# A change to a kernel

A Trainium2 kernel in Tile. Each change is traced through the code before it is run; then its result is given, and at the end why.

## The inputs

From the reference program:

~~~python
D_MODEL = 1024
BATCH = 1
SEQ = 1024
DEPTH = 1
DEC_BATCH = 8
DEC_SEQ = 16
PAST_LEN = 1024
CHUNK = 64
SSD_HEADS = 8
SSD_HEAD_DIM = 64
D_SSD = SSD_HEADS * SSD_HEAD_DIM
SSD_GROUPS = 2
D_STATE = 64
SSD_CONV = 4
D_XBC = D_SSD + 2 * SSD_GROUPS * D_STATE
D_SSD_IN = D_SSD + D_XBC + SSD_HEADS
ATTN_HEADS = 8
KV_HEADS = 2
HEAD_DIM = 64
D_ATTN = ATTN_HEADS * HEAD_DIM
D_KV = KV_HEADS * HEAD_DIM
WINDOW = 128
WIN_CHUNKS = WINDOW // CHUNK
D_MIX = D_SSD + D_ATTN
D_IN = D_SSD_IN + D_ATTN + 2 * D_KV
D_FF = 2816
FFN_CONV = 3
EPS = 1e-6
kernel_name = 'hybrid_ssd_swa_streaming_encoder'
~~~

The reference program's inputs, by name, type and shape:

~~~text
x_prompt: float32 [1, 1024, 1024]
x_sample: float32 [8, 16, 1024]
c_prompt: float32 [1, 1024]
c_sample: float32 [8, 1024]
state_ssm: float32 [1, 8, 8, 64, 64]
cache_conv_ssd: float32 [1, 8, 3, 768]
cache_attn_k: float32 [1, 8, 128, 2, 64]
cache_attn_v: float32 [1, 8, 128, 2, 64]
cache_conv_ffn: float32 [1, 8, 2, 5632]
w_ada: float32 [1, 1024, 6144]
b_ada: float32 [1, 6144]
norm_mix: float32 [1, 1024]
w_in: float32 [1, 1024, 2056]
conv_ssd_w: float32 [1, 4, 768]
conv_ssd_b: float32 [1, 768]
dt_bias: float32 [1, 8]
a_log: float32 [1, 8]
d_skip: float32 [1, 8]
ssd_norm: float32 [1, 512]
q_norm: float32 [1, 64]
k_norm: float32 [1, 64]
sinks: float32 [1, 8]
w_out: float32 [1, 1024, 1024]
norm_ffn: float32 [1, 1024]
w_up: float32 [1, 1024, 5632]
conv_ffn_w: float32 [1, 3, 5632]
conv_ffn_b: float32 [1, 5632]
w_down: float32 [1, 2816, 1024]
~~~

## The kernel

This version passes the check below. Parts that the changes do not touch are left out, as marked.

~~~python
from contextlib import ExitStack
import concourse.bass as bass
import concourse.tile as tile
from concourse import mybir
F32 = mybir.dt.float32
F32R = mybir.dt.float32r
BF16 = mybir.dt.bfloat16
AF = mybir.ActivationFunctionType
ALU = mybir.AluOpType
AX = mybir.AxisListType
PSUM = bass.MemoryType.PSUM
DRAM = bass.MemoryType.DRAM
P = 128
NT = 1152
GN = 384
EPS = 1e-6
NF = 22
HT = 576
HC = 288
NE = 6
LA = 3
KD = 11
CST = dict(ident=128, triu=128, btriu=128, strict=128, bstrict=128, sbias=144, bmask=8, ones=32,
           sel=1, expo=24, bada=48, nm=8, nf=8, cw=30, dtb=8, alog=8, dsk=4, ssdn=4, qn=1, kn=1,
           sink=8, sinks=1)
CO = {}
# ... lines 27 to 30 left out
NCST = _o
GB, CB = 3, 4
def body(ctx, tc, d):
    nc = tc.nc
    V, S, G_, T = nc.vector, nc.scalar, nc.gpsimd, nc.tensor
    pool = lambda name, **k: ctx.enter_context(tc.tile_pool(name=name, **k))
    main = pool("main", bufs=1)
    dram = pool("dram", bufs=1, space=DRAM)
    pst, rt = ExitStack(), ExitStack()
    pp = pst.enter_context(tc.tile_pool(name="pp", bufs=4, space=PSUM))
    rp_ = rt.enter_context(tc.tile_pool(name="acts", bufs=1, side="right"))
    x1d = dram.tile([P, 8, NT], F32, name="x1d")
    gd = dram.tile([NF, P, NT], F32, name="gd")
    p1d = dram.tile([NE, P, HT], F32, name="p1d")
    c11d = dram.tile([NE, P, HT], F32, name="c11d")
    lows = {nm: dram.tile([n, P, w], F32, name="low_" + nm)
            for nm, n, w in (("kv", 2, 1056), ("q", 4, 1024), ("f", 10, 1024), ("o", 8, 1024))}
    def R():
        return (rp_.tile([P, 4, GN], F32R, name="Rh", tag="Rh", bufs=6),
                rp_.tile([P, 4, GN], F32R, name="Rl", tag="Rl", bufs=6))
    def rawt():
        return main.tile([P, 1056], F32, name="raw", tag="raw", bufs=5)
    def gps(nm="g"):
        return pp.tile([P, 512], F32, name=nm, tag="g", bufs=GB)
    def cps(nm="c"):
        return pp.tile([P, 512], F32, name=nm, tag="c", bufs=CB)
    def mps(nm="m"):
        return pp.tile([P, 512], F32, name=nm, tag="m", bufs=8 - GB - CB)
    sys_wp = ['q']
    def unit(src, n, k):
        raw = rawt()
        nc.sync.dma_start(out=raw[:, :n], in_=src)
        wh = main.tile([P, 1056], F32R, name="wh", tag="wh", bufs=3)
        wl = main.tile([P, 1056], F32R, name="wl", tag="wl", bufs=3)
        S.copy(wh[:, :n], raw[:, :n])
        nm, g, u = k
        keep = 1 if nm in ("kv", "q") else 0
        if nm in lows and g > keep:
# ... lines 69 to 72 left out
        if nm in lows and g == keep:
# ... lines 74 to 92 left out
    def W(key, ahead=2):
        upto = min(len(units), pos[key] + 1 + ahead)
        while state["n"] < upto:
            k, src, n = units[state["n"]]
            made[k] = unit(src, n, k)
            state["n"] += 1
        return made.pop(key)
    cst = main.tile([P, NCST], F32, name="cst")
    C = {k: cst[:, o:o + n] for k, (o, n) in CO.items()}
    ident = C["ident"]
    mod = main.tile([P, 48, 9], F32, name="mod")
    cs = main.tile([P, 8, 32], F32, name="cs")
    nc.sync.dma_start(out=cs, in_=d["cT"])
    S.activation(cs, cs, AF.Silu)
    A1 = main.tile([P, 8, 9], F32, name="A1")
    A2 = main.tile([P, 8, 9], F32, name="A2")
    sm = lambda shape, tag, bufs=2: main.tile(shape, F32, name=tag, tag=tag, bufs=bufs)
    LATE = {"z", "qT", "xs", "rs", "ss", "sq"}
    fr, lt = ExitStack(), ExitStack()
    lp = lt.enter_context(tc.tile_pool(name="late", bufs=1, side="right"))
    fp = fr.enter_context(tc.tile_pool(name="front", bufs=1))
    ft = lambda shape, tag, bufs=1, dt=F32: (lp if tag in LATE else fp).tile(shape, dt, name=tag, tag=tag, bufs=bufs)
# ... lines 115 to 118 left out
    rstd2 = main.tile([P, 3, 3], F32, name="rstd2")
# ... lines 120 to 122 left out
    def ada_mm(ps, c, k0, n):
        for kt in range(k0, k0 + n):
            raw = rawt()
            nc.sync.dma_start(out=raw[:, :1024], in_=d["w_ada"][c - 2, kt])
            for i in range(4):
                g = 32 * i
                T.matmul(ps[g:g + 32, :256], cs[:, kt, :], raw[:, i * 256:(i + 1) * 256],
                         start=kt == k0, stop=kt == k0 + n - 1, tile_position=(0, g))
    def ada_end(c, ms, ps):
        p2 = ps[:, 256:]
        for i in range(2):
            T.transpose(p2[:, i * P:(i + 1) * P], ms[:, i * P:(i + 1) * P], ident)
        v = p2.rearrange("p (i g r) -> p g i r", i=2, g=4)[:, :, :, 0:9]
        f0 = 8 * c
        V.tensor_tensor(mod[:, f0:f0 + 8, :].rearrange("p (g i) r -> p g i r", i=2), v,
                        C["bada"][:, f0:f0 + 8].rearrange("p (g i) -> p g i", i=2).unsqueeze(3)
                        .broadcast_to([P, 4, 2, 9]), op=ALU.add)
# ... lines 140 to 161 left out
    def ada_part(i):
        c, k = divmod(i, 4)
        ps = gps("ada")
        ada_mm(ps, c, 2 * k, 2)
        if k == 0:
            acc_ms[c] = ft([P, 256], "ms", 1)
            V.tensor_copy(acc_ms[c], ps[:, :256])
        else:
            V.tensor_tensor(acc_ms[c], acc_ms[c], ps[:, :256], op=ALU.add)
        if k == 3:
            ada_end(c, acc_ms[c], ps)
    def scale_rows(A, norm, c0, half):
        s0 = c0 * 4 + 4 * half
        V.scalar_tensor_tensor(A[:, 4 * half:4 * half + 4, :], mod[:, s0:s0 + 4, :], 1.0,
                               norm[:, 4 * half:4 * half + 4].unsqueeze(2).broadcast_to([P, 4, 9]),
                               op0=ALU.add, op1=ALU.mult)
    def sq_sum(ss, src, first, tag="sq", eng=G_):
        if first:
            S.activation(ss, src, AF.Square)
        else:
            sq = ft([P, GN], tag, 2 if tag == "sq" else 3)
            S.activation(sq, src, AF.Square)
            eng.tensor_tensor(ss, ss, sq, op=ALU.add)
    def rstd_of(ss, n, out):
        p2 = mps("rstd")
        for t in range(3):
            T.matmul(p2[:, t:t + 1], ss[:, t * P:(t + 1) * P], C["ones"][:, 0:1], start=True, stop=True)
        V.tensor_scalar(out, p2[:, 0:3], 1.0 / n, EPS, op0=ALU.mult, op1=ALU.add)
        G_.tensor_tensor(out, out, C["expo"][:, :3], op=ALU.pow)
    def replicate(rstd, copy=False):
        rp = mps("replicate")
        for t in range(3):
            T.matmul(rp[:, t * P:(t + 1) * P], rstd[:, t:t + 1].broadcast_to([P, P]), ident,
                     start=True, stop=True)
        if not copy:
            return rp
        rs = ft([P, GN], "rs", 1)
        S.copy(rs, rp[:, :GN])
        return rs
    def modulate(g, src, rstd, A, c0):
        h = [R(), R()]
        for _ in mod_steps(g, src, rstd, A, c0, h):
            pass
        return h
    def mod_steps(g, src, rstd, A, c0, h):
        rp = replicate(rstd, True)
        n = GN if g < 2 else 256
        B = mod[:, 4 * c0:4 * c0 + 8, :]
        for kt in range(8):
# ... lines 211 to 233 left out
            V.scalar_tensor_tensor(hl[:, :n], xs[:, :n], B[:, kt, 0:1], hh[:, :n].bitcast(F32),
                                   op0=ALU.add, op1=ALU.subtract)
            if g == 2 and kt % 4 == 3 and isinstance(src, list):
                eng = (V, G_)[kt // 4]
# ... lines 238 to 245 left out
                S.copy(hv[0][:, :, 256:], xa)
                eng.tensor_tensor(hv[1][:, :, 256:], xa, hv[0][:, :, 256:].bitcast(F32), op=ALU.subtract)
    def s0_stats(g, src=None):
        if src is None:
# ... lines 250 to 263 left out
        return r
    def traced():
        return nc.cur_bb.bb.instructions[-1]
    def mm3(ps, lh, ll, rh, rl, first, last):
        T.matmul(ps, lh, rh, start=first, stop=False)
        T.matmul(ps, ll, rh, start=False, stop=False)
        T.matmul(ps, lh, rl, start=False, stop=last)
    def xk(h, kt):
        a, b = h[kt // 4]
        return a[:, kt % 4, :], b[:, kt % 4, :]
    def gemm_fm(ps, w, h, first=0):
        wh, wl = w
        for i in range(8):
            kt = (i + first) % 8
            xh, xl = xk(h, kt)
            c = slice(kt * P, (kt + 1) * P)
            mm3(ps, wh[:, c], wl[:, c], xh, xl, i == 0, i == 7)
    dts = {}
    def half(grp):
        return slice(64 * grp, 64 * grp + 64)
    def kv_mm(g, h, ps, us, ws=None, ks=range(4)):
        for u in us:
            wh, wl = ws or W(("kv", g, u))
            for t in range(3):
                for k in ks:
                    kt = 4 * u + k
                    xh, xl = xk(h, kt)
                    ts = slice(t * P, (t + 1) * P)
                    cc = slice(264 * k, 264 * k + 264)
                    mm3(ps[t][:, :264], xh[:, ts], xl[:, ts], wh[:, cc], wl[:, cc], kt == 0, kt == 7)
    def s1_kv(g, ps):
# ... lines 295 to 308 left out
        V.tensor_tensor(kv_, kv_, ss.unsqueeze(3).broadcast_to([P, 3, 2, 64]), op=ALU.mult)
        pt = mps("s1_kv")
        for t in range(3):
            T.transpose(pt[:, t * P:(t + 1) * P], kn[:, t, :], ident)
        if g > 0:
            for w in KH + KL:
                G_.tensor_copy(w[:, 0:P], w[:, GN:512].bitcast(F32))
        for i in range(2):
            r, o = half(i), half(1 - i)
            S.activation(KH[i][r, P:], pt[r, :GN], AF.Copy, scale=C["kn"][r])
            V.scalar_tensor_tensor(KL[i][r, P:], pt[r, :GN], C["kn"][r], KH[i][r, P:].bitcast(F32),
                                   op0=ALU.mult, op1=ALU.subtract)
            G_.tensor_copy(KH[i][o, P:], KH[i][r, P:].bitcast(F32))
            G_.tensor_copy(KL[i][o, P:], KL[i][r, P:].bitcast(F32))
# ... lines 323 to 328 left out
    def s1_dt(g, dt, dta):
# ... lines 330 to 332 left out
        D = lambda tag: sm([P, 3, 8], tag, 1)
# ... lines 334 to 336 left out
        V.tensor_tensor(ab, ab, dt, op=ALU.min)
        S.activation(e, ab, AF.Exp)
        V.tensor_scalar(ab, e, 2.0, None, op0=ALU.add)
        V.reciprocal(ab, ab)
        V.tensor_tensor(e, e, ab, op=ALU.mult)
        V.tensor_tensor(s2, e, e, op=ALU.mult)
# ... lines 343 to 345 left out
        V.scalar_tensor_tensor(po, po, 1.0, e, op0=ALU.add, op1=ALU.mult)
        V.tensor_scalar(dt, dt, 0.0, None, op0=ALU.max)
        V.scalar_tensor_tensor(dt, po, 2.0, dt, op0=ALU.mult, op1=ALU.add)
        V.tensor_tensor(dta, dt, aneg.unsqueeze(1).broadcast_to([P, 3, 8]), op=ALU.mult)
# ... lines 350 to 354 left out
        for a, b, m1, m2 in parts:
            T.matmul(pa[:, a:b], C[m1], dtf[:, a:b], start=True, stop=True)
            T.matmul(pa[:, 32 + a:32 + b], C[m2], dtf[:, a:b], start=True, stop=True)
        V.tensor_copy(acs.rearrange("p a b -> p (a b)"), pa[:, 0:24])
        S.activation(de.rearrange("p a b -> p (a b)"), pa[:, 32:56], AF.Exp)
        dts[g] = (dt, dta, acs, de)
    def q_mm(g, h, ps, us, ws=None):
        for u in us:
            wh, wl = ws or W(("q", g, u))
            for t in range(3):
                for k in range(2):
                    kt = 2 * u + k
                    xh, xl = xk(h, kt)
                    ts = slice(t * P, (t + 1) * P)
                    cc = slice(512 * k, 512 * k + 512)
                    mm3(ps[t], xh[:, ts], xl[:, ts], wh[:, cc], wl[:, cc], kt == 0, kt == 7)
    def s1_q(g, ps):
        QQ = [ft([P, 4, GN], tag, dt=F32R) for tag in ("qT", "qU")]
        for t in range(3):
# ... lines 374 to 384 left out
            for j in range(4):
                T.transpose(pt[:, j * P:(j + 1) * P], qn[:, j * P:(j + 1) * P], ident)
            if g == 2 and t == 2:
                qs = ft([P, 512], "qn", 3)
# ... lines 389 to 393 left out
            for i in range(2):
                r, o = half(i), half(1 - i)
                qh, ql = (QQ[i][a, :, t * P:(t + 1) * P] for a in (r, o))
                S.activation(qh, pv[r], AF.Copy, scale=C["qn"][r])
                V.scalar_tensor_tensor(ql, pv[r], C["qn"][r], qh.bitcast(F32), op0=ALU.mult, op1=ALU.subtract)
        return QQ
    def conv(g, f, ps, xbc):
        n = GN if g < 2 else 256
        raw = ft([P, 411], "craw", 2)
# ... lines 403 to 438 left out
    NORM = (G_, V)
    def softmax_tail(negm, tot, sink, n):
        es = sm([P, n], f"es{n}")
        V.tensor_tensor(es, sink, negm, op=ALU.add)
        S.activation(es, es, AF.Exp)
        V.tensor_tensor(tot, tot, es, op=ALU.add)
        V.reciprocal(tot, tot)
        return tot
    def attn_a(g, t, grp, qT):
# ... lines 448 to 457 left out
        for hp in range(2):
            s = cps("attn_s")[:, :2 * nk].rearrange("p (h k) -> p h k", h=2)
            h0 = 4 * grp + 2 * hp
            for i in range(2):
                T.matmul(s[:, i, :], slope[:, h0 + i, :], dist[:, b0:], start=True, stop=False)
                T.matmul(s[:, i, :], qT[grp][:, 2 * hp + i, sl], KH[grp][:, w0:w0 + nk], start=False, stop=False)
                T.matmul(s[:, i, :], qT[grp][:, 2 * hp + i, sl], KL[grp][:, w0:w0 + nk], start=False, stop=True)
            hs = slice(2 * hp, 2 * hp + 2)
            V.tensor_reduce(negm[:, hs], s, axis=AX.X, op=ALU.max)
# ... lines 467 to 474 left out
    def attn_b(a):
        Pv, nkt, _ = a
        PT = ft([P, 2, 512], "PT", 2)
        for kt in range(nkt):
            pt = cps("attn_t")
            for h in range(4):
                T.transpose(pt[:, h * P:(h + 1) * P], Pv[:, h, kt * P:(kt + 1) * P], ident)
            if kt == 0:
                S.copy(PT[:, kt, :], pt)
            else:
                V.tensor_copy(PT[:, kt, :], pt)
        return PT
    def attn_c(t, a, PTs, mix):
        _, nkt, kt0 = a
        sl = slice(t * P, (t + 1) * P)
        o = cps("attn_o")
        for kt in range(nkt):
            for grp in range(2):
                T.matmul(o[64 * grp:64 * grp + 64, :], vT[:, kt0 + kt, 64 * grp:64 * grp + 64], PTs[grp][:, kt, :],
                         start=kt == 0, stop=kt == nkt - 1, tile_position=(0, 64 * grp))
        ov = o.rearrange("p (h q) -> p h q", h=4)
        S.copy(mix[0][:, :, sl], ov)
        V.tensor_tensor(mix[1][:, :, sl], ov, mix[0][:, :, sl].bitcast(F32), op=ALU.subtract)
    def attention(g, qT, mix):
        n = 3 if g < 2 else 2
        a, b = {}, {}
        def A(i):
            if i < 2 * n:
                a[i] = attn_a(g, i // 2, i % 2, qT)
# ... lines 504 to 513 left out
    def attn_sample(qT, mix):
# ... lines 515 to 529 left out
        for b0 in (0, 3, 6):
            nb = min(3, 8 - b0)
            s = cps("attn_sample")[:, :432].rearrange("p (b k) -> p b k", b=3)
            for b in range(b0, b0 + nb):
                for grp in range(2):
                    rows = slice(64 * grp, 64 * grp + 64)
                    T.matmul(s[rows, b - b0, :], qs[rows, 64 * b:64 * b + 64], kcv[rows, b, :],
                             start=True, stop=True, tile_position=(64 * grp, 64 * grp))
            V.scalar_tensor_tensor(Pv[:, b0:b0 + nb, :], s[:, :nb, :], 0.125,
                                   C["sbias"].unsqueeze(1).broadcast_to([P, nb, 144]), op0=ALU.mult, op1=ALU.add)
        negm = sm([P, 8], "negm8", 1)
        sums = sm([P, 8], "sums8", 1)
        V.tensor_reduce(negm, Pv, axis=AX.X, op=ALU.max)
# ... lines 543 to 546 left out
        V.tensor_tensor(Pv, Pv, rinv.unsqueeze(2).broadcast_to([P, 8, 144]), op=ALU.mult)
        PT = ft([P, 2, 512], "PT", 2)
        PTv = PT.rearrange("p a (b r) -> p (a b) r", b=4)
        for half in range(2):
            pt = cps("attn_sample")
            for b in range(4):
                T.transpose(pt[:, b * P:(b + 1) * P], Pv[:, 4 * half + b, 0:128], ident)
            S.copy(PT[:, half, :], pt)
        po = cps("attn_sample")
        Po = ft([P, P], "ys")
        V.tensor_copy(Po.rearrange("p (b k) -> p b k", b=8), Pv[:, :, 128:144])
        T.transpose(po[:, 0:128], Po, ident)
        Pm = ft([P, 2, 512], "PT", 2)
        Pmv = Pm.rearrange("p a (b r) -> p (a b) r", b=4)
# ... lines 561 to 564 left out
        for grp in range(2):
            rows = slice(64 * grp, 64 * grp + 64)
            T.matmul(ov[rows], vT[:, 8, rows], Pmv[:, :, rows], start=True, stop=False, tile_position=(0, 64 * grp))
        for b in range(8):
            for grp in range(2):
                rows = slice(64 * grp, 64 * grp + 64)
                T.matmul(ov[rows, b, :], vc[b // 4][:, b % 4, rows], PTv[:, b, rows], start=False, stop=b == 7,
                         tile_position=(0, 64 * grp))
        o4 = o.rearrange("p (b r q) -> p r b q", b=8, r=4)
        mh = mix[0][:, :, 256:384].rearrange("p r (b q) -> p r b q", b=8)
        ml = mix[1][:, :, 256:384].rearrange("p r (b q) -> p r b q", b=8)
        for r in range(4):
            S.copy(mh[:, r], o4[:, r])
            V.tensor_tensor(ml[:, r], o4[:, r], mh[:, r].bitcast(F32), op=ALU.subtract)
    def ssd_1(g, t, xbc):
        gi = 3 * g + t
# ... lines 581 to 584 left out
        BT, CT = xbc[:, 0, sl], xbc[:, 1, sl]
# ... lines 586 to 588 left out
        gt = cps("ssd_gt")
        T.matmul(gt[:, 0:256], BT, cz.rearrange("p a b -> p (a b)"), start=True, stop=True)
        T.transpose(gt[:, 256:384], BT, ident)
        GT = ft([P, 2, P], "GT", 1)
        V.tensor_tensor(GT, gt[:, :256].rearrange("p (a b) -> p a b", a=2),
# ... lines 594 to 599 left out
        for grp in range(2):
            rp = cps("ssd_rp")
            for h in range(4):
                T.matmul(rp[:, h * P:(h + 1) * P], dta[:, 4 * grp + h:4 * grp + h + 1].broadcast_to([P, P]), msk,
                         start=True, stop=True)
            L, E = L2[:, grp], E2[:, grp]
            for h in range(4):
                V.tensor_scalar(L[:, h, :], rp[:, h * P:(h + 1) * P], acs[:, 4 * grp + h:4 * grp + h + 1], 0.0,
                                op0=ALU.subtract, op1=ALU.min)
            S.activation(E.rearrange("p a b -> p (a b)"), rp, AF.Exp)
            S.activation(L, L, AF.Exp)
# ... lines 611 to 615 left out
        for j in range(4):
            T.transpose(px[:, j * P:(j + 1) * P], xbc[:, 2 + j, sl], ident)
        xdt = ft([P, 8, 64], "xdt", 1)
        xw = ft([P, 8, 64], "xw", 2)
        V.tensor_tensor(xdt, px.rearrange("p (h d) -> p h d", h=8), dt.unsqueeze(2).broadcast_to([P, 8, 64]), op=ALU.mult)
        G_.tensor_tensor(xw, xdt, de.unsqueeze(2).broadcast_to([P, 8, 64]), op=ALU.mult)
        return Bt, ce, L2, E2, xdt, xw
    def ssd_2(g, t, xbc, z, one):
# ... lines 624 to 627 left out
        if samp:
            h0 = []
            for hf in range(2):
                hb = ft([P, 2, 512], "PT", 2) if hf == 0 else ft([P, 1152], "P", 2)[:, :1024].rearrange("p (a b) -> p a b", a=2)
                nc.sync.dma_start(out=hb.rearrange("p a b -> p (a b)"), in_=d["h0A"][hf])
                h0.append(hb.rearrange("p a (b k) -> p (a b) k", b=2))
        y = cps("ssd_y")
        for j in range(4):
            grp = j // 2
            j0 = j * P
            for c in range(2):
                h = 2 * j + c
                T.matmul(y[half(c), j0:j0 + P], xdt[:, h, :], L2[:, grp, h % 4, :],
                         start=True, stop=gi in (0, 8), tile_position=(0, 64 * c))
            if 0 < gi < 8:
                for c in range(2):
                    h = 2 * j + c
                    T.matmul(y[half(c), j0:j0 + P], sz[:, grp, 64 * (h % 4):64 * (h % 4) + 64], ce[:, h % 4, :],
                             start=False, stop=True, tile_position=(0, 64 * c))
        if samp:
            y2 = cps("ssd_y").rearrange("p (a g t) -> p g a t", a=2, g=2)
            cz = CZ[gi % 2]
            for b in range(8):
                bs = slice(16 * b, 16 * b + 16)
                for a in range(2):
                    T.matmul(y2[:, :, a, bs], h0[b // 4][:, b % 4, P * a:P * a + P], cz[:, :, bs], start=True, stop=True)
            for c in range(2):
                V.tensor_tensor(ce.rearrange("p (g a) t -> p g a t", g=2)[half(c)], y2[half(c)],
                                E2[half(c), :, c::2, :], op=ALU.mult)
        else:
            ps = cps("ssd_st")
            for grp in range(2):
                T.matmul(ps[half(grp), :256], Bt[:, half(grp)], xw[:, 4 * grp:4 * grp + 4, :],
                         start=True, stop=True, tile_position=(0, 64 * grp))
            for grp in range(2):
                sv = sz[half(grp), grp, :].rearrange("p (h d) -> p h d", h=4)
# ... lines 664 to 677 left out
    def ssd_state(one):
        Bt, ce, L2, E2, xdt, xw, hBs = one
        for j in range(4):
# ... lines 681 to 685 left out
            ps = cps("ssd_st")
            T.matmul(ps, xw[:, 2 * j:2 * j + 2, :], Bm.rearrange("p a b -> p (a b)"), start=True, stop=True)
            hB = hBs[:, 512 * (j % 3):512 * (j % 3) + 512].rearrange("p (b n) -> p b n", b=8)
            if j == 3:
# ... lines 690 to 695 left out
    def ssd_3(g, t, z, mix):
# ... lines 697 to 702 left out
        p2 = cps("ssd_n")
        T.matmul(p2[:, 0:1], ys, C["ones"][:, 0:1], start=True, stop=True)
        r = sm([P, 1], "rstdy")
        V.tensor_scalar(r, p2[:, 0:1], 1.0 / 512, EPS, op0=ALU.mult, op1=ALU.add)
        G_.tensor_tensor(r, r, C["expo"][:, :1], op=ALU.pow)
        rp = cps("ssd_n")
        T.matmul(rp[:, 0:P], r.broadcast_to([P, P]), ident, start=True, stop=True)
        for j in range(4):
            V.scalar_tensor_tensor(z[:, j, sl], z[:, j, sl], C["ssdn"][:, j:j + 1], rp[:, 0:P], op0=ALU.mult, op1=ALU.mult)
        S.copy(mix[0][:, :, sl], zv)
        V.tensor_tensor(mix[1][:, :, sl], zv, mix[0][:, :, sl].bitcast(F32), op=ALU.subtract)
    def ssd(g, xbc, z):
        mix = R()
# ... lines 716 to 727 left out
        if g == 2:
            with tc.issue_after(traced()):
                ssd_state(one[2] + (hBs,))
        return mix
    def out_proj(g, mix, keep=None, hook=None, ha=None):
        n = GN if g < 2 else 256
        ss = ft([P, GN], "ss", 1) if g < 2 else ha.tile([P, GN], F32, name="ss2")
        for o in range(8):
# ... lines 736 to 742 left out
            V.scalar_tensor_tensor(y[:, :n], ps[:, :n], g1[:, 0:1], xs[:, :n], op0=ALU.mult, op1=ALU.add)
            ev = traced()
            if g == 2:
                tm = sm([P, P], "tm", 1)
# ... lines 747 to 786 left out
    KH = [ft([P, 512], f"kh{i}", dt=F32R) for i in range(2)]
    KL = [ft([P, 512], f"kl{i}", dt=F32R) for i in range(2)]
# ... lines 789 to 791 left out
    CZ = [ft([P, 2, P], f"cz{i}") for i in range(2)]
# ... lines 793 to 812 left out
            qps = [gps("s1_q") for _ in range(3)]
            q_mm(g, hs[g], qps, [0, 1, 2, 3])
        qT = s1_q(g, qps)
        s1_dt(g, *dtp)
        mixA[g] = R()
        attention(g, qT, mixA[g])
        if g == 0:
            hs[1] = modulate(1, d["xT"][1], s0_stats(1), A1, 0)
        if g == 1:
            out_proj(0, [mixS[0], mixA[0]])
            hs[2] = modulate(2, d["xT"][2], s0_stats(2), A1, 0)
        dat[g] = s1_f(g, hs[g])
    for hf in range(2):
        scale_rows(A2, C["nf"], 8, hf)
    mixS[2] = ssd(2, *dat[2])
    kept = lambda tag: [rp_.tile([P, 4, GN], F32, name="x1k", tag=tag, bufs=6) for _ in range(2)]
    x1k = [kept("Rl"), kept("Rh")]
    for i in range(2):
        nc.sync.dma_start(out=x1k[0][i], in_=x1d[:, 4 * i:4 * i + 4, 0:GN])
    def scaled(g):
        rs = replicate(rstd2[:, g, :], True)
        for kt in range(8):
            xs = x1k[g][kt // 4][:, kt % 4, :]
            V.scalar_tensor_tensor(xs, xs, A2[:, kt, 0:1], rs, op0=ALU.mult, op1=ALU.mult)
            yield kt
    todo = scaled(0)
    out_proj(1, [mixS[1], mixA[1]], x1k[1], lambda ev: next(todo, None))
    for _ in todo:
        pass
    fr.close()
    lp_, hs_, fx = ExitStack(), ExitStack(), ExitStack()
    ha = lp_.enter_context(tc.tile_pool(name="ha", bufs=1, reuse_waits="tile"))
    operand = lambda pl, nm: tuple(pl.tile([P, 4, HT], F32R, name=nm + c, tag=nm + c) for c in "hl")
    B11, B21 = operand(ha, "B11"), operand(ha, "B21")
    def quarter(nm, dt=F32):
        return ha.tile([P, 4, HT], dt, name=nm, tag="X", bufs=4)
    X11, X21, X12, X22 = (quarter("X" + n) for n in ("11", "21", "12", "22"))
    M2 = mod[:, 24:32, :]
    evs = {}
    def split(op, x, ks):
        S.copy(op[0][:, ks, :], x[:, ks, :])
        evs["ACT"] = traced()
        V.tensor_tensor(op[1][:, ks, :], x[:, ks, :], op[0][:, ks, :].bitcast(F32), op=ALU.subtract)
    def tsums(c):
        V.tensor_tensor(X12[:, :, c], X22[:, :, c], X12[:, :, c], op=ALU.subtract)
        V.tensor_tensor(X11[:, :, c], X11[:, :, c], X12[:, :, c], op=ALU.add)
    def tsum4(c):
        V.tensor_tensor(X21[:, :, c], X21[:, :, c], X11[:, :, c], op=ALU.subtract)
    def both():
        s1 = scaled(1)
        for kt in range(8):
            for g in range(2):
                if g == 1:
                    next(s1)
                xs = x1k[g][kt // 4][:, kt % 4, :]
                x1, x2 = ((X11, X12), (X21, X22))[kt // 4]
                parts = [(x1[:, kt % 4, 0:GN], xs)] if g == 0 else [
                    (x1[:, kt % 4, GN:HT], xs[:, 0:192]), (x2[:, kt % 4, 0:192], xs[:, 192:GN])]
                for o, x in parts:
                    S.activation(o, x, AF.Identity, bias=M2[:, kt, 0:1])
                if g == 1:
                    split((B11, B21)[kt // 4], (X11, X21)[kt // 4], slice(kt % 4, kt % 4 + 1))
                yield
        tsums(slice(0, 192))
        tsum4(slice(0, 192))
    todo = both()
    def hook(ev):
        with tc.issue_after(ev):
            for _ in range(2):
                next(todo, None)
    ss2 = out_proj(2, [mixS[2], mixA[2]], [X12[:, :, 192:HT], X22[:, :, 192:HT]], hook, ha)
    for _ in todo:
        pass
    pst.close()
    pq = pool("pq", bufs=4, space=PSUM, reuse_waits="tile")
    def bank(nm):
        return pq.tile([P, 2, 512], F32, name=nm, tag="b", bufs=4)
    lt.close()
    rt.close()
    fp_ = fx.enter_context(tc.tile_pool(name="ffn", bufs=1, side="right", reuse_waits="tile"))
    hb = hs_.enter_context(tc.tile_pool(name="hb", bufs=1, side="right", reuse_waits="tile"))
    wt = lambda shape, tag, bufs=1, dt=F32: fp_.tile(shape, dt, name=tag, tag=tag, bufs=bufs)
    fw = wt([P, 44, 4], "fw")
    nc.sync.dma_start(out=fw, in_=d["fw"])
    fso = wt([P, 44, 18], "fso")
    nops = [0]
    cur = []
    def wop(x):
        i = nops[0] % 2
        nops[0] += 1
        if i == 0:
            cur[:] = [main.tile([P, 1056], F32R, name=nm, tag=nm, bufs=3) for nm in ("wh", "wl")]
        h, l = (t[:, 512 * i:512 * i + 512] for t in cur)
        S.copy(h, x)
        evs["ACT"] = traced()
        V.tensor_tensor(l, x, h.bitcast(F32), op=ALU.subtract)
        return h, l
    def product(ps, a, b, first=True):
        for c in range(2):
            cc = slice(HC * c, HC * c + HC)
            for kt in range(4):
                m = slice(kt * P, kt * P + P)
                for n, (x, y) in enumerate(((a[0], b[0]), (a[1], b[0]), (a[0], b[1]))):
                    T.matmul(ps[:, c, 0:HC], x[:, m], y[:, kt, cc], start=first and kt + n == 0,
                             stop=kt == 3 and n == 2, skip_group_check=True)
    def bk(ps):
        return ps[:, :, 0:HC]
    def two(x):
        return x.rearrange("p (c n) -> p c n", c=2)
    ntmp = [0]
    def tmp():
        ntmp[0] += 1
        return tm4[:, ntmp[0] % 4, :]
    def fill(j):
        u = rawt()
        nc.sync.dma_start(out=u[:, :1024], in_=d["w_up"][2 * j])
        X = bank("P1")
        product(X, wop(u[:, 0:512]), B11)
        pc = wt([P, NT], "uy", 2)
        p, c = pc[:, 0:HT], pc[:, HT:NT]
        S.copy(two(p), bk(X))
        nc.sync.dma_start(out=p1d[j], in_=p)
        Y = bank("P2")
        product(Y, wop(u[:, 512:1024]), B21)
        V.tensor_tensor(two(c), two(p), bk(Y), op=ALU.add)
        nc.sync.dma_start(out=c11d[j], in_=c)
    def mod2(q):
        Xq = (X12, X22)[q]
        for kt in range(4 * q, 4 * q + 4):
            xs = Xq[:, kt % 4, 192:448]
            V.scalar_tensor_tensor(xs, xs, A2[:, kt, 0:1], rs[:, :256], op0=ALU.mult, op1=ALU.mult)
            S.activation(xs, xs, AF.Identity, bias=M2[:, kt, 0:1])
        kk = slice(4 * q, 4 * q + 4)
        xa = Xq[:, :, 448:HT]
        xv = xa.rearrange("p k (b q) -> p k b q", b=8)
        bc = lambda m: m[:, kk, 1:9].unsqueeze(3).broadcast_to([P, 4, 8, 16])
        V.tensor_tensor(xa, xa, rs[:, 256:GN].unsqueeze(1).broadcast_to([P, 4, P]), op=ALU.mult)
        V.tensor_tensor(xv, xv, bc(A2), op=ALU.mult)
        V.tensor_tensor(xv, xv, bc(M2), op=ALU.add)
    hi = {nm: hb.tile([P, 4, HT], F32R, name=nm, tag=nm) for nm in ("B22", "B22l", "T4", "T3", "T1", "T2", "T2l")}
    def halves(nm, x, l):
        h = hi[nm]
        for k0 in (0, 2):
            split((h, l), x, slice(k0, k0 + 2))
        return h, l
    fill(0)
    rb = bank("rst")
    for t in range(3):
        T.matmul(rb[:, 0, t:t + 1], ss2[:, t * P:(t + 1) * P], C["ones"][:, 0:1], start=True, stop=True)
    r2 = rstd2[:, 2, :]
    V.tensor_scalar(r2, rb[:, 0, 0:3], 1.0 / 1024, EPS, op0=ALU.mult, op1=ALU.add)
    G_.tensor_tensor(r2, r2, C["expo"][:, :3], op=ALU.pow)
    fill(1)
    for t in range(3):
        T.matmul(rb[:, 1, t * P:(t + 1) * P], r2[:, t:t + 1].broadcast_to([P, P]), ident, start=True, stop=True)
    rs = rb[:, 1, 0:GN]
    fill(2)
    mod2(0)
    mod2(1)
    fill(3)
    tsums(slice(192, HT))
    fill(4)
    T2 = halves("T2", X11, hi["T2l"])
    ev2 = traced()
    with tc.issue_after(ev2), tc.issue_after(evs["ACT"]):
        tsum4(slice(192, HT))
        B22 = halves("B22", X22, hi["B22l"])
        V.tensor_tensor(X22, X22, X11, op=ALU.subtract)
    fill(5)
    T1 = halves("T1", X22, quarter("T1l", F32R))
    ev1 = traced()
    T3 = halves("T3", X12, quarter("T3l", F32R))
    T4 = halves("T4", X21, quarter("T4l", F32R))
    tm4 = quarter("tm4")
    def opened(u):
        raw = wt([P, 1170], "uraw", 3)
        V.memset(raw[:, 0:2], 0.0)
        rv = raw[:, 1026:1170].rearrange("p (b q) -> p b q", b=8)
        ca = wt([P, 8, 2], "cfc", 2)
        nc.sync.dma_start(out=ca, in_=d["cfc"][:, u])
        V.tensor_copy(rv[:, :, 0:2], ca)
        return raw, rv
    def half1(dst):
        return dst[0][:, 2:2 + HT]
    def half2(dst, e, ps):
        raw, rv = dst
        V.tensor_tensor(raw[:, 578:866], e[:, 0:288], ps[:, 0, 0:288], op=ALU.add)
        V.tensor_tensor(raw[:, 866:1026], e[:, 288:448], ps[:, 1, 0:160], op=ALU.add)
        V.tensor_tensor(rv[:, :, 2:18], e[:, 448:576].rearrange("p (b q) -> p b q", b=8),
                        ps[:, 1, 160:288].rearrange("p (b q) -> p b q", b=8), op=ALU.add)
    def conv_ff(u, dst, late=False):
        raw, rv = dst
        if u // 2 == NF - 1 and not late:
            late_convs.append((u, dst))
            return
        y = wt([P, NT], "uy", 2)
        k = fw[:, u, :]
        yv = y[:, 1024:].rearrange("p (b q) -> p b q", b=8)
        S.activation(y[:, :1024], raw[:, 2:1026], AF.Identity, bias=k[:, 3:4], scale=k[:, 2:3])
        S.activation(yv, rv[:, :, 2:18], AF.Identity, bias=k[:, 3:4], scale=k[:, 2:3])
        for j in range(2):
            V.scalar_tensor_tensor(y[:, :1024], raw[:, j:j + 1024], k[:, j:j + 1], y[:, :1024], op0=ALU.mult, op1=ALU.add)
            V.scalar_tensor_tensor(yv, rv[:, :, j:j + 16], k[:, j:j + 1], yv, op0=ALU.mult, op1=ALU.add)
        G_.tensor_copy(fso[:, u, 0:2], raw[:, 1024:1026])
        G_.tensor_copy(fso[:, u, 2:18].rearrange("p (b q) -> p b q", b=8), rv[:, :, 16:18])
        if u % 2:
            S.activation(y, y, AF.Silu)
            gates[u // 2] = y
            return
        j = u // 2
        V.tensor_tensor(y, y, gates.pop(j), op=ALU.mult)
        if order.index(j) < KD:
            V.tensor_tensor(y[:, HT:], y[:, HT:], y[:, :HT], op=ALU.subtract)
        nc.sync.dma_start(out=gd[j], in_=y)
    late_convs, gates = [], {}
    class Pair:
        def __init__(q, j):
            q.j, q.early = j, j < NE
        def load(q):
            q.u, q.g = rawt(), rawt()
            nc.sync.dma_start(out=q.u[:, :1024], in_=d["w_up"][2 * q.j])
            nc.sync.dma_start(out=q.g[:, :1024], in_=d["w_up"][2 * q.j + 1])
            q.A11, q.A12, q.A21, q.A22 = q.u[:, 0:512], q.u[:, 512:1024], q.g[:, 0:512], q.g[:, 512:1024]
        def sums(q):
            q.S1 = wt([P, 512], "S1", 2)
            V.tensor_tensor(q.S1, q.A21, q.A22, op=ALU.add)
            V.tensor_tensor(q.A21, q.A11, q.A21, op=ALU.subtract)
            V.tensor_tensor(q.A11, q.S1, q.A11, op=ALU.subtract)
        def evac(q, dst, ps):
            if q.early:
                V.tensor_tensor(two(dst), two(q.p), bk(ps), op=ALU.add)
            else:
                S.copy(two(dst), bk(ps))
        def prep(q, n):
            if n == "P1":
                q.o = {"P1": wop(q.A11)}
                q.sums()
                return
            if n == "P6" and q.early:
                q.o = {}
                q.sums()
            if n == "P3":
                V.tensor_tensor(q.A12, q.A12, q.A11, op=ALU.subtract)
            q.o[n] = wop({"P6": q.A11, "P5": q.S1, "P7": q.A21, "P2": q.A12, "P4": q.A22, "P3": q.A12}[n])
        def run(q, n):
            a = q.o.pop(n)
            if n == "P1":
                q.X = bank("P1")
                product(q.X, a, B11)
                q.p = tmp()
                q.evac(q.p, q.X)
            elif n == "P6":
                if q.early:
                    q.X = bank("P6")
                    q.p = tmp()
                    nc.sync.dma_start(out=q.p, in_=p1d[q.j])
                product(q.X, a, T2, q.early)
                q.U2 = wt([P, NT], "uy", 2)[:, :HT] if q.j == NF - 1 else tmp()
                q.evac(q.U2, q.X)
            elif n == "P5":
                q.Z = bank("P5")
                product(q.Z, a, T1)
                if q.early:
                    q.c22()
            elif n == "P7":
                product(q.X, a, T3, False)
                q.U3 = tmp()
                q.evac(q.U3, q.X)
                if q.early:
                    q.ru = opened(2 * q.j)
                    nc.sync.dma_start(out=half1(q.ru), in_=c11d[q.j])
                else:
                    q.c22()
            elif n == "P2":
                Y = bank("P2")
                product(Y, a, B21)
                q.ru = opened(2 * q.j)
                V.tensor_tensor(two(half1(q.ru)), two(q.p), bk(Y), op=ALU.add)
            elif n == "P4":
                product(q.X, a, T4, False)
                q.evac(half1(q.rg), q.X)
                conv_ff(2 * q.j + 1, q.rg)
            else:
                product(q.Z, a, B22, False)
                if q.j < NF - 1:
                    half2(q.ru, q.U2, q.Z)
                conv_ff(2 * q.j, q.ru)
        def c22(q):
            q.rg = opened(2 * q.j + 1)
            half2(q.rg, q.U3, q.Z)
    order = []
    late_ = list(range(NE, NF))
    for j in range(NE):
        order += [late_.pop(0), j]
    order += late_
    seq, prev = [], None
    for j in order:
        q = Pair(j)
        p3 = [(prev, "P3")] if prev else []
        if q.early:
            seq += [(q, "P6")] + p3 + [(q, n) for n in ("P7", "P5", "P4")]
        else:
            seq += [(q, "P1")] + p3 + [(q, n) for n in ("P6", "P5", "P7", "P2", "P4")]
        prev = q
    seq.append((prev, "P3"))
    firsts = [i for i, (q, n) in enumerate(seq) if n == ("P6" if q.early else "P1")]
    loaded, prepped = 0, 0
    for i in range(len(seq)):
        while loaded < len(firsts) and firsts[max(loaded - 1, 0)] <= i + 1:
            seq[firsts[loaded]][0].load()
            loaded += 1
        while prepped < min(len(seq), i + 1 + LA):
            with tc.issue_after(ev2 if prepped < 3 else ev1):
                seq[prepped][0].prep(seq[prepped][1])
            prepped += 1
        seq[i][0].run(seq[i][1])
    hs_.close()
    lp_.close()
    ds = ExitStack()
    dl = pool("downl", bufs=1, reuse_waits="tile")
    WA = [dl.tile([P, 1024], F32, name=f"wa_{m}") for m in range(KD)]
    WB = [[None, dl.tile([P, 512], F32, name=f"wbh_{m}")] for m in range(KD)]
    for m in range(KD - 4):
        WB[m][0] = dl.tile([P, 512], F32, name=f"wbl_{m}")
    xrs = [dl.tile([P, 4, HT], F32, name=f"xr_{i}") for i in range(3)]
    pbuf = dl.tile([P, 4, HT], F32, name="pbuf")
    T2s = [dl.tile([P, HT], F32, name="T2_0")]
    lo_, hi_ = slice(0, 512), slice(512, 1024)
    t1, t2 = slice(0, HT), slice(HT, NT)
    K1, K2 = order[:KD], order[KD:]
    SEQ = [(n, m) for n in ("P1", "P6", "P7", "P4", "P2", "P5", "P3") for m in range(KD)]
    SRC = dict(P1=[(K1, t1)], P6=[(K1, t2), (K2, t2)], P7=[(K1, t1)], P4=[(K2, t1)], P2=[(K2, t1)],
               P5=[(K1, t2)], P3=[(K2, t2)])
    raws, ops = {}, {}
    st = dict(loaded=0, prepped=0)
    def wload(k, t, c):
        nc.sync.dma_start(out=t, in_=d["w_down"][k, :, c])
    def dload(s):
        n, m = SEQ[s]
        if n == "P1":
            wload(K1[m], WA[m][:, lo_], lo_)
        raws[s] = []
        for kk, c in SRC[n]:
            r = rawt()
            nc.sync.dma_start(out=r[:, :HT], in_=gd[kk[m], :, c])
            raws[s].append(r)
        evs["SP"] = traced()
        if n == "P1":
            wload(K1[m], WA[m][:, hi_], hi_)
        with tc.issue_after(evs["SP"]):
            if n == "P1" and m > 3:
                wload(K2[m - 4], WB[m - 4][1], hi_)
            elif n == "P6" and m < 4:
                wload(K2[m + 7], WB[m + 7][1], hi_)
            elif n == "P7":
                wload(K2[m], WB[m][0], lo_)
    def bop(x):
        h = dl.tile([P, HT], F32R, name="gh", tag="gh", bufs=4)
        l = dl.tile([P, HT], F32R, name="gl", tag="gl", bufs=4)
        S.copy(h, x)
        V.tensor_tensor(l, x, h.bitcast(F32), op=ALU.subtract)
        return h, l
    def dprep(s):
        n, m = SEQ[s]
        rs_ = raws.pop(s)
        x = rs_[0][:, :HT]
        tt = V.tensor_tensor
        a11, a21 = WA[m][:, lo_], WA[m][:, hi_]
        a12, a22 = WB[m]
        if n == "P1":
            a, b = wop(a11), bop(x)
            tt(a11, a11, a21, op=ALU.subtract)
        elif n == "P6":
            y = rs_[1]
            tt(T2s[m], y[:, :HT], x, op=ALU.subtract)
            tt(y[:, :512], a22, a11, op=ALU.subtract)
            a, b = wop(y[:, :512]), bop(T2s[m])
        elif n == "P7":
            tt(x, T2s[m], x, op=ALU.subtract)
            a, b = wop(a11), bop(x)
            with tc.issue_after(traced()):
                tt(a21, a21, a22, op=ALU.add)
        elif n == "P4":
            tt(x, x, T2s[m], op=ALU.subtract)
            a, b = wop(a22), bop(x)
        elif n == "P2":
            a, b = wop(a12), bop(x)
            with tc.issue_after(traced()):
                tt(a12, a12, a22, op=ALU.subtract)
        elif n == "P5":
            a, b = wop(a21), bop(x)
            with tc.issue_after(traced()):
                tt(a12, a12, a11, op=ALU.add)
        else:
            a, b = wop(a12), bop(x)
        ops[s] = a, b
        return traced()
    def held():
        return sum(len(r) for r in raws.values())
    def advance(upto):
        ev = None
        while st["prepped"] < min(len(SEQ), upto):
            while st["loaded"] < min(len(SEQ), st["prepped"] + 4):
                n, m = SEQ[st["loaded"]]
                if held() + len(SRC[n]) > 5:
                    break
                dload(st["loaded"])
                st["loaded"] += 1
            ev = evs["DVE"] = dprep(st["prepped"])
            st["prepped"] += 1
        return ev
    def resid(t, r, c):
        nc.sync.dma_start(out=t, in_=x1d[:, 4 * r:4 * r + 4, c])
        return t
    def fma(x, o, r, c, ps=None, p=None):
# ... lines 1228 to 1237 left out
        else:
            parts = [(x[:, 0:448], p[:, 0:448])]
            sp = p[:, 448:HT]
        for y, q in parts:
            V.scalar_tensor_tensor(y, q, g2[:, 0:1], y, op0=ALU.mult, op1=ALU.add)
        tm = sm([P, P], "tm", 1)
        V.tensor_tensor(tm.rearrange("p (b q) -> p b q", b=8), sp.rearrange("p (b q) -> p b q", b=8),
                        g2[:, 1:9].unsqueeze(2).broadcast_to([P, 8, 16]), op=ALU.mult)
        V.tensor_tensor(x[:, 448:HT], x[:, 448:HT], tm, op=ALU.add)
    def done(x, o, r, c):
        nc.sync.dma_start(out=d["yT"][4 * r + o, :, c], in_=x)
    def dmul(acc, s, o):
        n, m = SEQ[s]
        a, b = ops[s]
        first = m == 0 and n in ("P1", "P2", "P5")
        oc = slice(o * P, (o + 1) * P)
        for c in range(2):
            cc = slice(HC * c, HC * c + HC)
            for i, (x, y) in enumerate(((a[0], b[0]), (a[1], b[0]), (a[0], b[1]))):
                T.matmul(acc[o][:, c, 0:HC], x[:, oc], y[:, cc], start=first and i == 0,
                         stop=m == KD - 1 and i == 2, skip_group_check=True)
    HOME = dict(P1=(0, t1), P6=(0, t2), P7=(1, t2))
    FIN = dict(P4=(1, t1), P2=(0, t1), P5=(1, t2), P3=(0, t2))
    xr, hold = {}, []
    ev = advance(1)
    with tc.issue_after(ev):
        half2(prev.ru, prev.U2, prev.Z)
    for c in late_convs:
        with tc.issue_after(evs["ACT"]):
            ev = advance(st["prepped"] + 1)
        with tc.issue_after(ev), tc.issue_after(evs["ACT"]):
            conv_ff(*c, True)
    nc.sync.dma_start(out=d["o_cf"], in_=fso)
    fx.close()
    dr = ds.enter_context(tc.tile_pool(name="downr", bufs=1, side="right", reuse_waits="tile"))
    T2s += [dr.tile([P, HT], F32, name=f"T2_{m}") for m in range(1, KD)]
    for m in range(KD - 4, KD):
        WB[m][0] = dr.tile([P, 512], F32, name=f"wbl_{m}")
    nt = len(SEQ)
    TAIL = 4
    for s in range(nt):
# ... lines 1279 to 1282 left out
        for h in {("P6", 1): [HOME["P1"]], ("P7", 1): [HOME["P6"]], ("P7", 8): [HOME["P7"]]}.get((n, m), []):
            with tc.issue_after(evs["SP"]):
                xr[h] = resid(xrs.pop(0), *h)
        m0 = 3 if n == "P4" else KD - 4
        if m0 <= m < m0 + 4 and hold:
            h, p = hold[0]
            with tc.issue_after(evs["DVE"]):
                fma(xr[h][:, m - m0, :], m - m0, *h, p=p[:, m - m0, :])
            if m == m0 + 3:
                hold.clear()
        if (n, m) == ("P4", 7):
            with tc.issue_after(evs["SP"]):
                xr[FIN[n]] = resid(pbuf, *FIN[n])
        if s < nt - TAIL:
            for o in range(4):
                dmul(acc, s, o)
        elif s == nt - 1:
            for o in range(4):
                for q in range(nt - TAIL, nt):
# ... lines 1302 to 1315 left out
def kernel(**inputs):
# ... lines 1317 to 1320 left out
    I = {k: np.asarray(v) for k, v in inputs.items()}
    f = np.float32
    cc = lambda a: np.ascontiguousarray(a)
    def fm(v):
        return v.reshape(-1, P).T
    x = np.concatenate([I["x_prompt"][0], I["x_sample"].reshape(P, 1024)], 0)
    A = {}
# ... lines 1328 to 1346 left out
    A["w_out"] = cc(wo.reshape(8, P, 8, P).transpose(2, 1, 0, 3).reshape(8, P, 1024))
    wu = I["w_up"][0].reshape(8, P, 2, NF, P).transpose(3, 2, 1, 0, 4)
    A["w_up"] = cc(wu.reshape(44, P, 1024))
    A["w_down"] = cc(I["w_down"][0].reshape(NF, P, 1024))
    s, t = np.arange(P)[:, None], np.arange(P)[None, :]
    blk = (s // 16) == (t // 16)
# ... lines 1353 to 1356 left out
    parts = dict(
        ident=np.eye(P), triu=s <= t, btriu=(s <= t) & blk, strict=s > t, bstrict=(s > t) & blk,
        sbias=-slope[r_ // 16][:, None] * np.abs((r_ % 16)[:, None] + 128 - k_[None, :]),
        bmask=(r_ // 16)[:, None] == np.arange(8)[None, :], ones=np.ones((P, 32)),
        sel=(r_ % 32 == 0)[:, None], expo=np.full((P, 24), -0.5),
        bada=fm(I["b_ada"][0]), nm=fm(I["norm_mix"][0]), nf=fm(I["norm_ffn"][0]),
        dtb=rep(I["dt_bias"][0]), alog=rep(I["a_log"][0]),
        dsk=fm(np.repeat(I["d_skip"][0], 64)), ssdn=fm(I["ssd_norm"][0]),
        qn=np.tile(I["q_norm"][0], 2)[:, None], kn=np.tile(I["k_norm"][0], 2)[:, None],
# ... lines 1366 to 1383 left out
    fw = np.concatenate([I["conv_ffn_w"][0], I["conv_ffn_b"]], 0)
    A["fw"] = cc(fw.reshape(4, 2, NF, P).transpose(3, 2, 1, 0).reshape(P, 44, 4))
    A["cfc"] = cc(I["cache_conv_ffn"][0].reshape(8, 2, 2, NF, P).transpose(4, 3, 2, 0, 1).reshape(P, 44, 8, 2))
    O = dict(yT=(8, P, NT), o_cs=(P, 6, 27), o_ks=(P, 8, P), o_vs=(112, 8, P), o_vo=(P, P), o_hp=(P, 256),
             o_hs=(4, P, 8, 64), o_kp=(P, P), o_vp=(P, P), o_cf=(P, 44, 18))
    nc = _bacc.Bacc("TRN2", target_bir_lowering=False, num_devices=1, dynamic_dma_scratch_size=1024)
    d = {}
    for k, a in A.items():
        d[k] = nc.dram_tensor("in_" + k, a.shape, mybir.dt.from_np(a.dtype), kind="ExternalInput").ap()
    for k, sh in O.items():
        d[k] = nc.dram_tensor("out_" + k, sh, F32, kind="ExternalOutput").ap()
    with tile.TileContext(nc, schedule_with_timeline_sim=True) as tc:
        with ExitStack() as ctx:
            body(ctx, tc, d)
    r = _run(nc, [{"in_" + k: a for k, a in A.items()}], core_ids=[0]).results[0]
    g = {k: np.asarray(r["out_" + k]) for k in O}
    y = g["yT"].transpose(2, 0, 1).reshape(NT, 1024)
    hp = g["o_hp"].reshape(2, 64, 4, 64).transpose(0, 2, 3, 1).reshape(1, 1, 8, 64, 64)
    hs = g["o_hs"].reshape(4, 2, 64, 8, 64).transpose(3, 0, 1, 2, 4).reshape(1, 8, 8, 64, 64)
# ... lines 1403 to 1408 left out
    vs = np.concatenate([g["o_vs"].transpose(1, 0, 2), g["o_vo"].reshape(8, 16, P)], 1).reshape(1, 8, P, 2, 64)
    cf = g["o_cf"].reshape(P, NF, 2, 18).transpose(3, 2, 1, 0).reshape(18, 2 * NF * P)
    return (cc(y[:1024])[None], cc(y[1024:]).reshape(8, 16, 1024), cc(hp), cc(hs), cc(cs[:3])[None, None],
            cc(cs[3:]).reshape(1, 8, 3, 768), cc(kp), cc(ks), cc(vp), cc(vs), cc(cf[:2])[None, None],
            cc(cf[2:]).reshape(1, 8, 2, 2 * NF * P))
~~~

## The check

Each version is built for the chip and then run in the instruction-level simulator with its race detector on. The run must end, and the outputs must be finite and agree with the reference within bounds. A version can fail by a data race, a semaphore race, a deadlock, NaN or inf, wrong values, a read of memory that it has not written, or a refusal by the build. The simulator fills memory that was never written with NaN and refuses most reads of bytes that still belong to an earlier tile. Tile gives a tile its slot at its first write; tiles of one tag take their slots in the order in which the code first writes them, while other ready work may be reordered; a deadlock over slots is found when the kernel is built.

## Change 1, to the kernel above

~~~diff
--- before.py
+++ after.py
@@ -846,7 +846,7 @@
     B11, B21 = operand(ha, "B11"), operand(ha, "B21")
     def quarter(nm, dt=F32):
         return ha.tile([P, 4, HT], dt, name=nm, tag="X", bufs=4)
-    X11, X21, X12, X22 = (quarter("X" + n) for n in ("11", "21", "12", "22"))
+    X11, X12, X21, X22 = (quarter("X" + n) for n in ("11", "12", "21", "22"))
     M2 = mod[:, 24:32, :]
     evs = {}
     def split(op, x, ks):
@@ -923,7 +923,7 @@
     def tmp():
         ntmp[0] += 1
         return tm4[:, ntmp[0] % 4, :]
-    def fill(j):
+    def fill(j, mid=None):
         u = rawt()
         nc.sync.dma_start(out=u[:, :1024], in_=d["w_up"][2 * j])
         X = bank("P1")
@@ -932,6 +932,8 @@
         p, c = pc[:, 0:HT], pc[:, HT:NT]
         S.copy(two(p), bk(X))
         nc.sync.dma_start(out=p1d[j], in_=p)
+        if mid:
+            mid()
         Y = bank("P2")
         product(Y, wop(u[:, 512:1024]), B21)
         V.tensor_tensor(two(c), two(p), bk(Y), op=ALU.add)
@@ -949,7 +951,7 @@
         V.tensor_tensor(xa, xa, rs[:, 256:GN].unsqueeze(1).broadcast_to([P, 4, P]), op=ALU.mult)
         V.tensor_tensor(xv, xv, bc(A2), op=ALU.mult)
         V.tensor_tensor(xv, xv, bc(M2), op=ALU.add)
-    hi = {nm: hb.tile([P, 4, HT], F32R, name=nm, tag=nm) for nm in ("B22", "B22l", "T4", "T3", "T1", "T2", "T2l")}
+    hi = {nm: hb.tile([P, 4, HT], F32R, name=nm, tag=nm) for nm in ("B22", "T1l", "T4", "T3", "T1", "T2", "T2l")}
     def halves(nm, x, l):
         h = hi[nm]
         for k0 in (0, 2):
@@ -962,9 +964,10 @@
     r2 = rstd2[:, 2, :]
     V.tensor_scalar(r2, rb[:, 0, 0:3], 1.0 / 1024, EPS, op0=ALU.mult, op1=ALU.add)
     G_.tensor_tensor(r2, r2, C["expo"][:, :3], op=ALU.pow)
-    fill(1)
-    for t in range(3):
-        T.matmul(rb[:, 1, t * P:(t + 1) * P], r2[:, t:t + 1].broadcast_to([P, P]), ident, start=True, stop=True)
+    def rows():
+        for t in range(3):
+            T.matmul(rb[:, 1, t * P:(t + 1) * P], r2[:, t:t + 1].broadcast_to([P, P]), ident, start=True, stop=True)
+    fill(1, rows)
     rs = rb[:, 1, 0:GN]
     fill(2)
     mod2(0)
@@ -976,13 +979,16 @@
     ev2 = traced()
     with tc.issue_after(ev2), tc.issue_after(evs["ACT"]):
         tsum4(slice(192, HT))
-        B22 = halves("B22", X22, hi["B22l"])
-        V.tensor_tensor(X22, X22, X11, op=ALU.subtract)
+        V.tensor_tensor(X11, X22, X11, op=ALU.subtract)
+        T1 = halves("T1", X11, hi["T1l"])
     fill(5)
-    T1 = halves("T1", X22, quarter("T1l", F32R))
+    T3 = halves("T3", X12, quarter("T3l", F32R))
     ev1 = traced()
-    T3 = halves("T3", X12, quarter("T3l", F32R))
-    T4 = halves("T4", X21, quarter("T4l", F32R))
+    with tc.issue_after(ev1), tc.issue_after(evs["ACT"]):
+        T4 = halves("T4", X21, quarter("T4l", F32R))
+    ev4 = traced()
+    with tc.issue_after(ev4), tc.issue_after(evs["ACT"]):
+        B22 = halves("B22", X22, quarter("B22l", F32R))
     tm4 = quarter("tm4")
     def opened(u):
         raw = wt([P, 1170], "uraw", 3)
@@ -1059,7 +1065,11 @@
             if n == "P1":
                 q.X = bank("P1")
                 product(q.X, a, B11)
-                q.p = tmp()
+                if q.j == order[0]:
+                    a = wt([P, NT], "uy", 2)
+                    q.p, q.U2 = a[:, :HT], a[:, HT:]
+                else:
+                    q.p = tmp()
                 q.evac(q.p, q.X)
             elif n == "P6":
                 if q.early:
@@ -1067,7 +1077,10 @@
                     q.p = tmp()
                     nc.sync.dma_start(out=q.p, in_=p1d[q.j])
                 product(q.X, a, T2, q.early)
-                q.U2 = wt([P, NT], "uy", 2)[:, :HT] if q.j == NF - 1 else tmp()
+                if q.j == NF - 1:
+                    q.U2 = wt([P, NT], "uy", 2)[:, :HT]
+                elif q.j != order[0]:
+                    q.U2 = tmp()
                 q.evac(q.U2, q.X)
             elif n == "P5":
                 q.Z = bank("P5")
@@ -1122,7 +1135,7 @@
             seq[firsts[loaded]][0].load()
             loaded += 1
         while prepped < min(len(seq), i + 1 + LA):
-            with tc.issue_after(ev2 if prepped < 3 else ev1):
+            with tc.issue_after(ev2 if prepped < 4 else ev1 if prepped < 6 else ev4):
                 seq[prepped][0].prep(seq[prepped][1])
             prepped += 1
         seq[i][0].run(seq[i][1])
~~~

### Trace

1. The hunks in order.
   - X quarters: creation order becomes X11, X12, X21, X22. Tag X, 4 slots, shape [P,4,576] F32.
   - `fill(j, mid=None)`: calls `mid()` after the P1 store to `p1d` and before `Y = bank("P2")`.
   - `hi`: the key "B22l" becomes "T1l". There are still seven tiles of one shape in pool `hb`.
   - `rows()`: the three replicate matmuls into `rb[:, 1, ...]` move into the middle of `fill(1)`.
   - Splits: X22-X11 is now written into X11. T1 is split from X11 with `hi["T1l"]`. T3, T4 and B22 follow with tag-X low parts, `ev1` is redefined and `ev4` is new.
   - Run P1 and P6: for `order[0]`, `q.p` and `q.U2` are two halves of one "uy" tile (2 slots) instead of `tm4` rows.
   - Prep gates: ev2 for indices 0 to 3, ev1 for 4 and 5, ev4 from 6.

2. Quarter order. The generator names and the unpack targets are permuted alike, so X12 receives the tile named X12. All four tiles have one shape and tag, four slots exist, and first writes decide the slots. `both()` and `out_proj` use the names only. Nothing reads one tile under another's name.

3. `hi`. Does any line still ask for `hi["B22l"]`? B22 now calls `quarter("B22l", F32R)`, and `hi["T1l"]` exists. T2 uses "T2" and "T2l", and the other highs are unchanged. There is no missing key, and the size stays 7 × 4 × 576 × 4 = 64,512 bytes per partition.

4. `rows`. `r2` and `rb` are assigned before `fill(1, rows)` is called. `rb[:, 0, 0:3]` is read by the Vector engine, then the GpSimd pow writes `r2` in SBUF, then the matmuls read `r2`.
   - `rb` is [P,2,512] F32, so half 1 is a 2 KiB bank of its own. As the Trainium skill's PSUM page states, a starting matmul clears bits over one 2 KiB bank in the quadrants it writes. The three column ranges have start and stop in one matmul each, so nothing accumulates there.
   - X of fill(1) is a different tile, and its group ended at `kt == 3 and n == 2` before `mid()`.
   - Could the PE wait for ever? Its wait is on pow, which waits on `tensor_scalar`, which waits on the ss2 matmuls of an earlier line. fill(1)'s Y is not among them.
   - Banks: rb, X and Y are three of four tiles.
   - `rs = rb[:, 1, 0:GN]` is taken after the call, and mod2 reads it after fill(2). Closed.

5. Values of the splits. After `tsums`, X12 = X22-X12 and X11 = X11+X12. T2 is split from X11.
   - Does `tsum4` still see that X11? Its line `X21 - X11` stands before `V.tensor_tensor(X11, X22, X11)`, so the overwrite is ordered behind that read and behind the T2 copies. It covers columns 192:576, and columns 0:192 were done in `both()`.
   - X11 then holds X22-T2, the value the old code put in X22. Output and second input share exactly the same addresses, element by element.
   - X22 is not modified any more, so splitting B22 later yields the same numbers as the earlier split did.
   - T3 from X12 and T4 from X21 have the same contents as before. Product operands are thus numerically unchanged.

6. Slots of tag X. Later tiles in write order are T3l, T4l, B22l and tm4.
   - T3l needs a free slot. X11's last accessors are the T1 splits, whose low part is in `hb`, so X11 frees without needing any X slot.
   - T4l: X12's last reader is the T3 split, which writes T3l, already placed.
   - B22l: X21's last reader is the T4 split.
   - tm4: X22's last reader is the B22 split.
   - Each link waits only on an earlier one. Would a fixed rotation break it? The first four in creation order are X11, X12, X21, X22, which gives the same pairing. If X12 and X21 were swapped by first write, a strict ring would hurt, but the old code with T3l second (reading X12 while X11 had gone to T1l) could not have run on a strict ring. Releases therefore decide, and the chain is free.

7. Edges. `ev2` is the last DVE subtract of T2, `ev1` that of T3, and `ev4` that of T4. `evs["ACT"]` at the T4 block is T3's last copy, and at the B22 block it is T4's. All point from earlier to later instructions.
   - Preps 0 to 3 are P1, P6, P5, P7 of pair 6. 4 and 5 are P2 and P4. 6 on are pair 0's P6, pair 6's P3 and so on, held behind ev4.
   - Does T4 wait on anything produced by prep 6? T4 needs X21 and X12's slot, neither fed by the pair loop. The wh/wl slots are freed by products whose operands T2, T1, T3 come from splits that take no wh/wl slot. No cycle.

8. uy lifetime. fill(4) and fill(5) take the two slots. In P1 of pair 6, `product(q.X, a, B11)` runs before `a` is rebound, and `a` is not used again as operand. The new tile A waits for fill(4)'s DMAs.
   - `q.p` = columns 0:576, written by the P1 copy and read in P2. `q.U2` = columns 576:1152, written in P6 and read by `half2` in P3.
   - P4 of pair 6 calls `conv_ff(13)`: y is tile B in fill(5)'s slot, kept in `gates[6]`.
   - Pair 0's P6 takes no uy. Then P3 of pair 6 does `half2`, A's last read, before `conv_ff(12)` asks for tile C. C takes A's slot, multiplies by B, and B frees. Pair 0's P4 then asks for D, B's slot. No third live tile occurs.
   - `order[0]` is 6, while NF-1 is 21, so the two P6 exceptions do not meet.

9. tm4 rotation. Pair 6 now uses only U3, row 1. Pair 0: p row 2, U2 row 3, U3 row 0. Pair 7: p row 1, U2 row 2, U3 row 3.
   - Is pair 0's U2 (row 3) read before pair 7 reuses it? P3 of pair 0 comes after pair 7's P1 and before its P7, which writes row 3. Yes.
   - Pair 7's p on row 1 follows c22 of pair 6, and U2 on row 2 follows pair 0's P4, the last read of its p.
   - A middle pair takes i, i+1, i+2, and the next takes i+3, i, i+1, the last of them after P3. The final pair takes p at i and U3 at i+1, whose former owner is the previous p, already dead. Safe.

10. tm4's first write is now pair 6's U3 in P7, waiting for the B22 split. The split needs T4 then T3, and none of these needs P7. P3 is the only product that reads B22, and it comes at index 7, after B22 is traced. Its Z sum stays from P5 in its own bank tile, as before, with the same three tiles X, Z, Y live.

11. Weighing. Omitted parts of `out_proj` do not take a changed argument. The riskiest new access is pair 6's U2 kept in a uy tile across `conv_ff(13)`; the `half2` line before `conv_ff(2 * q.j, q.ru)` closes it. Next is B22l in X21's slot, closed by the T4 split preceding it. No fault was found, so the forecast is a pass.

Verdict before the run: it passes the check (chance of passing: 90 in 100).

### Result

The version passed the check. It also gave the right result on a Trainium2 chip.

## Why change 1 passed

A near version deadlocked:

~~~text
DeadlockException: Deadlock detected!
Tile uraw_6394 (needed by I-6395, InstMemset from kernel.py::995) is waiting for a slot of tag 'uraw' (without tag= or offset=, a tile's tag is its name) of pool 'ffn' (bufs=3); all of that tag's slots are held by uraw_6170, uraw_6206, uraw_6358.
Tile cfc_6641 (needed by I-6642, InstDMACopy from kernel.py::998) is waiting for a slot of tag 'cfc' (without tag= or offset=, a tile's tag is its name) of pool 'ffn' (bufs=2); all of that tag's slots are held by cfc_6396, cfc_6605.
[cut]
~~~

From that version to this one:

~~~diff
--- before.py
+++ after.py
@@ -979,4 +979,5 @@
     ev2 = traced()
     with tc.issue_after(ev2), tc.issue_after(evs["ACT"]):
+        tsum4(slice(192, HT))
         V.tensor_tensor(X11, X22, X11, op=ALU.subtract)
         T1 = halves("T1", X11, hi["T1l"])
@@ -985,5 +986,4 @@
     ev1 = traced()
     with tc.issue_after(ev1), tc.issue_after(evs["ACT"]):
-        tsum4(slice(192, HT))
         T4 = halves("T4", X21, quarter("T4l", F32R))
     ev4 = traced()
~~~

The tightest place is the slot chain of tag "X" (4 slots), full with X11, X12, X21 and X22. T3l, in `T3 = halves("T3", X12, quarter("T3l", F32R))`, is its next tile. It needs X11's slot, because X12 is T3's own source, X21 is read for T4 and X22 for B22.

Here `tsum4(slice(192, HT))`, which reads X11, stands before `V.tensor_tensor(X11, X22, X11, op=ALU.subtract)` and the T1 split. The T1 low part lies in pool `hb`, so X11 is released with no "X" slot needed. T3l, T4l, B22l and tm4 then follow one by one.

In the near version `tsum4` stood under `tc.issue_after(ev1)`. That read of X11 waited for T3's last subtract, the subtract needed T3l's slot, and the slot needed that read finished: a cycle. The deciding rule comes from the code together with Tile's release of a slot after all accessors.

The printed message names only `uraw` and `cfc` of pool `ffn`, and is cut. These are likely the pair loop piled up behind the stalled T3, T4, B22 and tm4. The late `tsum4` would also have subtracted the overwritten X11, giving wrong values (not run: the build produced no program).

The trace in hindsight. The forecast was right. Step 6 decided it: "X11's last accessors are the T1 splits" holds only because step 5 put `tsum4` ahead of the overwrite. Neither step says that a later `tsum4` behind `ev1` would close a cycle, and step 11 ranked the `uy` tile as riskier. The recount agrees: 64,512 bytes for `hi`, prep indices 0 to 5 for pair 6, its P3 at index 7, `tm4` rows 1, then 2, 3, 0, then 1, 2, 3. The pass settles the doubts on `rows`, on the two-slot `uy` tag and on the gates for this build. Step 11 rests partly on left-out lines of `out_proj`.

To carry over. When a split or an in-place sum is moved and its low part takes a slot of the tag that its sources fill, list for each new tile the last reader of the slot it must get. Check that no `tc.issue_after` holds that reader behind the instruction that needs the slot.
